# A change to a kernel

A Trainium2 kernel in raw Bass. Each change is traced through the code before it is run; then its result is given, and at the end why.

## The inputs

From the reference program:

~~~python
D_MODEL = 2048
BATCH = 1
SEQ = 512
DEPTH = 1
HEAD_DIM = 64
N_Q_HEADS = 16
N_KV_HEADS = 4
Q_PER_KV = N_Q_HEADS // N_KV_HEADS
ATTN_WIDTH = N_Q_HEADS * HEAD_DIM
KV_WIDTH = N_KV_HEADS * HEAD_DIM
WINDOW = 128
BLOCK = 128
ROPE_THETA = 500000.0
ROT_DIM = HEAD_DIM // 4
CONV_WIDTH = D_MODEL // 2
CONV_K = 3
N_MEM = 256
X_HEADS = 4
X_HEAD_DIM = 128
X_WIDTH = X_HEADS * X_HEAD_DIM
D_FF = -(-8 * D_MODEL // (3 * 256)) * 256
IN_SIZES = (ATTN_WIDTH, KV_WIDTH, KV_WIDTH, CONV_WIDTH, CONV_WIDTH, CONV_WIDTH, D_MODEL, D_MODEL)
IN_WIDTH = sum(IN_SIZES)
EPS = 1e-6
kernel_name = "hybrid_swa_sink_shortconv_gated_merge"
_drawn_inputs = setup_inputs
def setup_inputs(seed: int = 0) -> dict:
    key = jax.random.key(seed)
    ks = jax.random.split(key, 20)
    f32 = jnp.float32
    def nrm(k, shape, scale):
        return jax.random.normal(k, shape, f32) * scale
    L, D = DEPTH, D_MODEL
    return {
        "x": nrm(ks[0], (BATCH, SEQ, D), 1.0),
        "mem": nrm(ks[1], (BATCH, N_MEM, D), 1.0),
        "g_mix": 1.0 + nrm(ks[2], (L, D), 0.02),
        "w_in": nrm(ks[3], (L, D, IN_WIDTH), D ** -0.5),
        "conv_w": nrm(ks[4], (L, CONV_K, CONV_WIDTH), CONV_K ** -0.5),
        "sinks": nrm(ks[5], (L, N_Q_HEADS), 0.5),
        "w_attn_o": nrm(ks[6], (L, ATTN_WIDTH, D), ATTN_WIDTH ** -0.5),
        "w_conv_o": nrm(ks[7], (L, CONV_WIDTH, D), CONV_WIDTH ** -0.5),
        "w_out": nrm(ks[8], (L, D, D), D ** -0.5),
        "g_xattn": 1.0 + nrm(ks[9], (L, D), 0.02),
        "g_mem": 1.0 + nrm(ks[10], (L, D), 0.02),
        "w_xq": nrm(ks[11], (L, D, X_WIDTH), D ** -0.5),
        "w_xkv": nrm(ks[12], (L, D, 2 * X_WIDTH), D ** -0.5),
        "w_xo": nrm(ks[13], (L, X_WIDTH, D), X_WIDTH ** -0.5),
        "g_ffn": 1.0 + nrm(ks[14], (L, D), 0.02),
        "w_gate_up": nrm(ks[15], (L, D, 2 * D_FF), D ** -0.5),
        "w_down": nrm(ks[16], (L, D_FF, D), D_FF ** -0.5),
        "g_final": 1.0 + nrm(ks[17], (D,), 0.02),
    }
def setup_inputs(seed=0):
    import zlib
    import numpy as np
    out = dict(_drawn_inputs(seed))
    spreads = {}
    factors = {'g_mix': 2.914,
     'sinks': 64.0,
     'g_xattn': 8.0,
     'g_mem': 8.0,
     'g_ffn': 14.119,
     'g_final': 7.987}
    for name, (base, spread) in spreads.items():
        noise = np.random.default_rng([zlib.crc32(name.encode()), seed]).standard_normal(out[name].shape)
        drawn = base * np.exp(spread * noise) if base else spread * noise
        out[name] = __import__('jax').numpy.asarray(drawn.astype(out[name].dtype))
    for name, factor in factors.items():
        out[name] = (out[name] * factor).astype(out[name].dtype)
    return out
~~~

## The kernel

This version passes the check below. Parts that the changes do not touch are left out, as marked.

~~~python
from contextlib import ExitStack
from dataclasses import dataclass
import numpy as np
import concourse.bass as bass
from concourse import mybir
F32 = mybir.dt.float32
F32R = mybir.dt.float32r
ACT = mybir.ActivationFunctionType
ALU = mybir.AluOpType
P = 128
D = 2048
SEQ = 512
NMEM = 256
KT = D // P
TT = SEQ // P
MT = NMEM // P
HD = 64
NQ = 16
# ... lines 19 to 27 left out
XHD = 128
FF = -(-8 * D // (3 * 256)) * 256
# ... lines 30 to 33 left out
Q0 = 0
K0 = NQ * HD
CB0 = K0 + 2 * NKV * HD
CC0 = CB0 + CONV
CH0 = CC0 + CONV
# ... lines 39 to 45 stand in the diff
B_XK = B_XQ + KT
B_XV = B_XK + KT
B_XO = B_XV + KT
B_G0 = B_XO + 4 * XH
# ... lines 50 to 57 stand in the diff
G_XV = G_XK + 1
G_XO = G_XV + 1
G_G0 = G_XO + 4
G_U0 = G_G0 + 1
G_DOWN = G_U0 + 1
G_LAST = G_DOWN + 4
RAW = 4
# ... lines 65 to 78 left out
def product_counts(blocks):
# ... lines 80 to 82 left out
    return {p: 2 * n for n, p in enumerate(order)}, 2 * len(order)
@dataclass
class Stage:
# ... lines 86 to 97 left out
    lo: object
# ... lines 99 to 122 left out
def build(nc, x, mem, g_mix, w_in, conv_w, sinks, w_attn_o, w_conv_o, w_out, g_xattn, g_mem,
          w_xq, w_xkv, w_xo, g_ffn, w_gate_up, w_down, g_final, rope, out):
    with ExitStack() as ctx:
        def sem(name):
            return ctx.enter_context(nc.semaphore(name))
        KB = 1024
        base = -(-nc.sbuf_base // 32) * 32
        size = 200 * KB + 7552
        ctx.enter_context(nc.sbuf_tensor("arena", [P, size + base - nc.sbuf_base], mybir.dt.uint8))
# ... lines 132 to 134 left out
        h_hi, h_lo = h_both[:, 0, :, :], h_both[:, 1, :, :]
# ... lines 136 to 146 left out
        x_nat = at("x_nat", 128 * KB, [P, TT, D])
# ... lines 148 to 157 left out
        mem_t = at("mem_t", 128 * KB, [P, KT, 2, NMEM], F32R)
# ... lines 159 to 185 left out
        ident = at("ident", o, [P, P]); o += 512
# ... lines 187 to 195 left out
        rmem = at("rmem", o + 128, [P, MT])
        rtm2 = at("rtm2", o + 160, [P, MT])
# ... lines 198 to 203 left out
        gmix, gx, gm, gf = (par[:, KT * i:KT * i + KT] for i in range(4))
        assert o <= size, o
        snap_a = ssq[:, :].rearrange("p (a n) -> p a n", a=2)
        odd_h = [v[:, :, :].rearrange("p (k e) n -> p e k n", e=2) for v in (h_hi, h_lo)]
# ... lines 208 to 232 left out
        y_dram = nc.dram_tensor("branches_spilled", [KT, P, 2, SEQ], F32, kind="Internal").ap()
        mrg_dram = nc.dram_tensor("merged_spilled", [KT, P, SEQ], F32, kind="Internal").ap()
        bank = [ctx.enter_context(nc.psum_tensor(f"bank{i}", [P, 512], F32)) for i in range(8)]
        A, B = bank[0:4], bank[4:8]
        def banks(g):
# ... lines 238 to 243 stand in the diff
        s_x = [sem(f"x_loaded{t}") for t in range(TT)]
        s_prow = sem("gains_loaded")
        s_small = sem("rope_sinks_loaded")
        s_mem = sem("mem_loaded")
# ... lines 248 to 250 left out
        s_raw = [sem(f"raw_loaded{i}") for i in range(RAW)]
# ... lines 252 to 254 left out
        s_done = sem("bank_done")
        s_freed = sem("bank_freed")
# ... lines 257 to 259 left out
        s_xhi = sem("x_hi_ready")
        s_xlo = sem("x_lo_ready")
# ... lines 262 to 322 left out
        mix = Stage(0, KT, 4, G_OPROJ + 7, *regions(A, B), m_both,
                    *mix_slots, *block_sems)
        ffn = Stage(KT, BLOCKS, 0, G_U0, *regions(B, A), s_both,
# ... lines 326 to 355 left out
        @block.sync
        def _(sp):
            sp.dma_start(x_nat[:, 0, :], x[0, 0:P, :]).then_inc(s_x[0], 16)
            for i, g in enumerate((g_mix, g_xattn, g_mem, g_ffn)):
# ... lines 360 to 367 stand in the diff
                if i is None:
                    if n >= RAW:
                        sp.wait_ge(s_lo, free)
                    src = w[row:row + 256, col:col + 512].rearrange("(b p) n -> p b n", p=P)
                    sp.dma_start(raw[:, n % RAW, :, :], src).then_inc(s_raw[n % RAW], 16)
                else:
                    need = sp.to_reg(i * (2 * per) + free)
# ... lines 375 to 384 stand in the diff
            with sp.Fori(0, 2) as i:
                for g, col in enumerate((CC0, CH0, CB0)):
                    for c in range(KT // 2):
                        load(B_CONV // 2 + 8 * g, 24, i, c, wi, 256 * c, i * 512 + col)
# ... lines 389 to 391 left out
            def gate_load(b, q):
# ... lines 393 to 396 left out
                else:
                    sp.wait_ge(mix.lo, mix.number(("P7", "P4", "P3")[0 if q == 1 else 2 if q == 3 else 1], b - 2) + 2)
                col = (GA0, GC0)[q % 2] + b * P
                sp.dma_start(braw[b % 2][:, q, :, :], gates[q // 2][:, :, col:col + P]).then_inc(mix.raw[b % 2][q], 16)
# ... lines 401 to 416 left out
            for p in range(RAW):
                sp.wait_ge(mix.lo, mix.number("P7" if p == 1 else "P3" if p == 3 else "P4", KT - 2) + 2)
# ... lines 419 to 421 left out
            for p in range(RAW, 4 * KP):
# ... lines 423 to 437 left out
            def block_load(b, q):
# ... lines 439 to 445 left out
                else:
                    sp.wait_ge(ffn.lo, ffn.number(("P7", "P4", "P3")[0 if q == 1 else 2 if q == 3 else 1], b - 2) + 2)
                col = (4 + b) * P + FF * (q % 2)
                sp.dma_start(braw[b % 2][:, q, :, :], halves[q // 2][:, :, col:col + P]).then_inc(ffn.raw[b % 2][q], 16)
# ... lines 450 to 472 left out
            for p in range(RAW):
                sp.wait_ge(ffn.lo, ffn.number("P7" if p == 1 else "P3" if p == 3 else "P4", BLOCKS - 2) + 2)
# ... lines 475 to 501 left out
        def _(pool):
            pool.memset(ident[:, :], 0.0).then_inc(s_const0, 1)
# ... lines 504 to 516 left out
            def branch_spill(n):
                kind, c = divmod(n, 4)
                pool.wait_ge(s_freed, 4 * (G_OPROJ + n) + 4)
# ... lines 520 to 528 left out
            for i in range(2):
                pool.wait_ge(s_freed, 4 * (G_OPROJ + 7) + 2 * i + 2)
# ... lines 531 to 542 left out
            pool.dma_start(h_lo.bitcast(F32), x_dram[:, :, :]).then_inc(s_xld, 16)
# ... lines 544 to 554 left out
        def _(pe):
            def wait_block(b0, per, i, k):
                pe.wait_ge(s_lo, b0 + k + 1 + (i * per if i is not None else 0))
            def columns(bk, k, n, hi, lo, width=SEQ, wait_bank=None, first=0):
                s = (first + k) % SPL
                for j in range(4):
# ... lines 561 to 565 left out
                    pe.matmul(o_, w_hi[:, s, c], lo, start=False, stop=False)
                    mm = pe.matmul(o_, w_lo[:, s, c], hi, start=False, stop=(k == n - 1))
                    if k == n - 1:
                        mm.then_inc(s_done, 1)
                if k < n - 1:
# ... lines 571 to 577 stand in the diff
                    pe.matmul(bk[j][:, :], hi[:, c], w_hi[:, s, :], start=(k == 0), stop=False)
                    pe.matmul(bk[j][:, :], hi[:, c], w_lo[:, s, :], start=False, stop=False)
                    mm = pe.matmul(bk[j][:, :], lo[:, c], w_hi[:, s, :], start=False, stop=(k == n - 1))
                    if k == n - 1:
                        mm.then_inc(s_done, inc)
                if k < n - 1:
                    mm.then_inc(s_used, 1)
            def freed(g, per=0, i=None):
                return lambda j: pe.wait_ge(s_freed, 4 * (g - 2) + j + 1 + (i * per if i is not None else 0))
            def square_sums(bk, n):
                pe.wait_ge(s_sqa, n)
                for t in range(TT):
                    mm = pe.matmul(bk[:, t:t + 1], ssq[:, t * P:(t + 1) * P], ones[:, 0:1], start=True, stop=True)
                mm.then_inc(s_sum, 1)
            def broadcast_rstd(bk, n):
                pe.wait_ge(s_rcol, n)
                for t in range(TT):
                    mm = pe.matmul(bk[:, t * P:(t + 1) * P], rcol[:, t:t + 1].to_broadcast([P, P]), ident[:, :],
# ... lines 596 to 611 stand in the diff
                if m == 6:
                    pe.wait_ge(s_par, 1)
            def qkv_transposes(g, t):
                pe.wait_ge(s_stage, 4 * g + t + 1)
                src = stage[:, t, :, :].rearrange("p h d -> p (h d)") if g < 2 else kdup[:, t, :, :, :].rearrange("p h a d -> p (h a d)")
# ... lines 617 to 635 stand in the diff
                p, n = divmod(u, TT)
                c0 = 0 if n else P
                pe.wait_ge(s_qkv, 12)
                if u:
                    pe.wait_ge(s_sm, u)
                for e in range(2):
                    q, ks = slice(n * P, (n + 1) * P), slice((n - 1) * P + c0, (n + 1) * P)
                    pe.matmul((S0, S1)[e][:, c0:256], q_s[:, p, e, q], k_hi[:, p // 2, ks], start=True, stop=False)
                    mm = pe.matmul((S0, S1)[e][:, c0:256], q_s[:, p, e, q], k_lo[:, p // 2, ks], start=False, stop=True)
                mm.then_inc(s_s, 1)
            def probs_transposes(u):
# ... lines 647 to 652 left out
                for c in range(0 if n else 1, 2):
                    for e in range(2):
                        mm = pe.transpose(PT[:, (2 * c + e) * P:(2 * c + e + 1) * P],
                                          probs[:, u % 3, e, c * P:(c + 1) * P], ident[:, :])
                mm.then_inc(s_pT, 1)
            def heads(u):
# ... lines 659 to 663 left out
                for c in range(c0, 2):
                    v_h, v_l = (v[:, n - 1 + c, p // 2, :, :].rearrange("p a d -> p (a d)") for v in (v_hi, v_lo))
                    for v, pt in ((v_h, pt_hi), (v_h, pt_lo), (v_l, pt_hi)):
                        mm = pe.matmul(O[:, 0:256], v, pt[:, c, :, :].rearrange("p e q -> p (e q)"), start=first,
                                       stop=(c == 1 and v is v_l))
                        first = False
                mm.then_inc(s_o, 1)
            for g in range(6):
                for k in range(KT):
                    wait_block(B_CONV + KT * g, 0, None, k)
                    if g == 0 and k == 0:
                        pe.wait_ge(s_qkv, 8)
                    def wb(j):
                        if g:
                            pe.wait_ge(s_freed, 4 * (G_CONV + g - 1) + j + 1)
                    columns(B, k, KT, h_hi[:, k, :], h_lo[:, k, :], wait_bank=wb)
# ... lines 680 to 691 left out
            for n in range(8):
                g = G_OPROJ + n
                src = attn_t if n < 4 else conv_t
                for k in range(CT):
# ... lines 696 to 698 left out
                    columns(banks(g), k, CT, src[:, k, 0, :], src[:, k, 1, :], wait_bank=freed(g))
            def product(st, name, b):
# ... lines 701 to 758 left out
                for half in range(2):
                    pe.wait_ge(st.lo, n + half + 1)
                    for q in range(4):
                        _, u_h = operand(st, name, 4 * half + q)
                        mm = pe.matmul(r[:, 1, :], st.slot_lo[st.slot(n + half)][:, q, :], u_h, start=False,
                                       stop=(half == 1 and q == 3), skip_group_check=on)
                    mm.then_inc(st.used, 1)
# ... lines 766 to 782 left out
            for c in range(4):
                for k in range(KT):
# ... lines 785 to 788 left out
                    columns(banks(G_WOUT + c), k, KT, src[:, 0, :], src[:, 1, :], wait_bank=blocks_freed(mix, c) if c < 2 else freed(G_WOUT + c))
            for k in range(KT):
                wait_block(B_XQ, 0, None, k)
                pe.wait_ge(s_hlo, k + 1)
                columns(banks(G_XQ), k, KT, h_hi[:, k, :], h_lo[:, k, :], wait_bank=freed(G_XQ))
                if k == 9:
                    square_sums(B[0], KT)
                if k == 12:
                    broadcast_rstd(B[0], 2)
                if 10 <= k < 14:
                    for m in range(2 * (k - 10), 2 * (k - 10) + 2):
                        kg, t = divmod(m, MT)
                        if m == 0:
                            pe.wait_ge(s_mn, MT)
                        if m >= 3:
                            pe.wait_ge(s_mtlo, m - 2)
                        for q in range(4):
                            mm = pe.transpose(B[1 + m % 3][:, q * P:(q + 1) * P],
                                              mem_n[:, t, (4 * kg + q) * P:(4 * kg + q + 1) * P], ident[:, :])
                        mm.then_inc(s_mT, 1)
            for k in range(KT):
# ... lines 810 to 813 left out
                columns(banks(G_XK), k, KT, mem_t[:, k, 0, :], mem_t[:, k, 1, :], width=NMEM)
            def x_scores(u):
# ... lines 816 to 820 left out
                pe.matmul(B[u % 4][:, 0:NMEM], xq_t[:, h, t * P:(t + 1) * P], kx[:, h, :],
                          start=True, stop=True).then_inc(s_xs, 1)
            def x_transposes(h):
                for c in range(MT):
                    if h:
                        pe.wait_ge(s_xpt, 2 * (h - 1) + c + 1)
                    else:
                        pe.wait_ge(s_freed, 4 * G_XQ + 3 + c)
                    for t in range(TT):
                        pe.wait_ge(s_xp, TT * h + t + 1)
                        mm = pe.transpose(A[2 + c][:, t * P:(t + 1) * P], px[:, TT * h + t, c * P:(c + 1) * P], ident[:, :])
# ... lines 832 to 838 stand in the diff
                    if u % TT == TT - 1:
                        x_transposes(u // TT)
            for h in range(XH):
                if h == 0:
                    pe.wait_ge(s_freed, 4 * G_XV + 4)
                pe.wait_ge(s_xpt, 2 * h + 2)
                for c in range(MT):
                    mm = pe.matmul(B[h][:, :], vx[:, c, h * XHD:(h + 1) * XHD], pt_x[:, h, c, :],
                                   start=(c == 0), stop=(c == MT - 1))
                mm.then_inc(s_xoo, 1)
            for c in range(4):
                for k in range(XH):
# ... lines 851 to 857 left out
                    columns(banks(G_XO + c), k, XH, xo_t[:, k, 0, :], xo_t[:, k, 1, :], wait_bank=wb)
            def hidden(g, b, per_g, per_b, i, norm=False):
                for k in range(KT):
# ... lines 861 to 863 left out
                    columns(banks(g), k, KT, h_hi[:, k, :], h_lo[:, k, :], wait_bank=freed(g, per_g, i))
                    if norm and k == 12:
                        square_sums(A[0], 2 * KT)
                    if norm and k == 14:
                        broadcast_rstd(A[0], 3)
# ... lines 869 to 872 left out
            for hh in range(2):
                for c in range(4):
                    g = G_DOWN + 4 * hh + c
                    b0 = B_DOWN + HH * (4 * hh + c)
                    free = blocks_freed(ffn, c) if hh == 0 and c < 2 else freed(g)
                    for k in range(HH):
# ... lines 879 to 883 left out
                        columns(banks(g), k, HH, act[:, 0, :], act[:, 1, :], wait_bank=free, first=b0)
            FB = banks(G_LAST)
            square_sums(FB[0], 3 * KT)
            for m in range(TT * 4):
                t, kg = divmod(m, 4)
                bk = bank[(m + 1) % 8] if FB is A else bank[(m + 5) % 8]
# ... lines 890 to 895 left out
                for q in range(4):
                    mm = pe.transpose(bk[:, q * P:(q + 1) * P], acc[:, 4 * kg + q, t * P:(t + 1) * P], ident[:, :])
                mm.then_inc(s_fT, 1)
        @block.scalar
        def _(act):
            def hi(b0, g, k, gain=None, per=0, gper=0, i=None):
                n = (b0 + k) // 2
                s = (b0 + k) % SPL
                if k % 2 == 0:
                    act.wait_ge(s_raw[n % RAW], 16 * (n // RAW + 1) + (i * (2 * per) if i is not None else 0))
                if k == SPL - 1 and g:
                    act.wait_ge(s_done, 4 * g + (i * (4 * gper) if i is not None else 0))
# ... lines 908 to 911 left out
                nc.scalar.activation(w_hi[:, s, :], raw[:, n % RAW, (b0 + k) % 2, :], ACT.Copy, scale=sc).then_inc(s_hi, 1)
            def group(b0, g, n, gain=None, per=0, gper=0, i=None, after=None):
                for k in range(n):
                    hi(b0, g, k, gain, per, gper, i)
                    if after and n > 4 and 4 <= k < 8:
                        after(k - 4)
# ... lines 918 to 928 stand in the diff
                    act.wait_ge(s_par, 1)
            def root(n, dst, var):
                act.wait_ge(s_var, n)
                nc.scalar.activation(dst, var, ACT.Sqrt).then_inc(s_root, 1)
            def qk_hi(g, t):
                act.wait_ge(s_tr, 4 * g + t + 1)
                src, ts = banks(g)[t][:, :].rearrange("p (k q) -> p k q", k=4), slice(t * P, (t + 1) * P)
                if g < 2:
                    for e in range(2):
                        r = slice(HD * e, HD * e + HD)
                        last = nc.scalar.activation(q_s[r, 4 * g:4 * g + 4, e, ts], src[r], ACT.Copy)
                else:
                    nc.scalar.activation(k_hi[:, :, ts], src, ACT.Copy)
# ... lines 942 to 959 stand in the diff
                act.wait_ge(s_sm, u + 1)
                for e in range(2):
                    nc.scalar.activation(probs[:, r, e, c0:256], probs[:, r, e, c0:256], ACT.Exp, bias=s[:, 1, e:e + 1],
                                         accum_out=s[:, 2, e:e + 1])
                nc.scalar.activation(s[:, 3, :], s[:, 4, :], ACT.Exp).then_inc(s_e, 1)
            def probs_out(u):
# ... lines 966 to 969 left out
                nc.scalar.activation(pt_hi[:, c0:2, :, :].rearrange("p c e q -> p (c e q)"),
                                     PT_[:, 256 * c0:512], ACT.Copy).then_inc(s_pthi, 1)
            def heads_hi(u):
                p, n = divmod(u, TT)
                act.wait_ge(s_o, u + 1)
                for e in range(2):
                    r = slice(HD * e, HD * e + HD)
                    last = nc.scalar.activation(attn_t[r, p, 0, n * P:(n + 1) * P], O_[r, e * P:(e + 1) * P], ACT.Copy)
                last.then_inc(s_ohi, 1)
            PT_, O_ = A[2], A[3]
            for g in range(6):
                for k in range(KT):
                    hi(B_CONV + KT * g, G_CONV + g, k, gmix)
                    if g == 0 and 10 <= k < 14:
                        qk_hi(2, k - 10)
                    if g == 3 and 8 <= k < 12:
                        act.wait_ge(s_freed, 4 * (G_CONV + 2) + k - 7)
                        nc.scalar.activation(conv_t[:, k - 8, 0, :], tile4[:, k - 8, :], ACT.Copy).then_inc(s_chi, 1)
# ... lines 988 to 995 left out
            def conv_hi(j):
                act.wait_ge(s_freed, 4 * (G_CONV + 5) + j + 1)
                nc.scalar.activation(conv_t[:, 4 + j, 0, :], tile4[:, j, :], ACT.Copy).then_inc(s_chi, 1)
# ... lines 999 to 1003 left out
            def branch_out(n, j):
# ... lines 1005 to 1010 left out
                act.wait_ge(s_done, 4 * g + j + 1)
                nc.scalar.activation(tile4[:, j, :], banks(g)[j][:, :], ACT.Copy).then_inc(s_freed, 1)
            def mixer_hi(t):
# ... lines 1014 to 1016 left out
                nc.scalar.activation(u_pair[:, t, 0:n, 0, :], acc[:, t, 0:n * TH].rearrange("p (a n) -> p a n", a=n), ACT.Copy).then_inc(s_uhi, 1)
# ... lines 1018 to 1021 left out
            def combination12_hi(c):
                for i in range(2):
                    act.wait_ge(s_msf, 4 * c + i + 1)
                    nc.scalar.activation(m_both[i][:, 2 * c:2 * c + 2, 0, :], combination_pairs(c)[i], ACT.Copy).then_inc(s_mshi, 1)
            def combination3_hi(c):
                act.wait_ge(s_used, B_OPROJ + 7 * CT + 4 - (G_OPROJ + 7))
                nc.scalar.activation(m_both[2][:, 2 * c:2 * c + 2, 0, :], combination_pairs(c)[2], ACT.Copy).then_inc(s_mshi, 1)
            def combination4_hi(c):
                act.wait_ge(s_done, 4 * (G_OPROJ + 7) + 4)
                nc.scalar.activation(m_both[3][:, 2 * c:2 * c + 2, 0, :], combination_pairs(c)[3], ACT.Copy).then_inc(s_mshi, 1)
            def block_hi(st, name, b):
                for half in range(2):
# ... lines 1034 to 1039 left out
                    elif s == SPL - 1 or st is ffn:
                        act.wait_ge(s_done, 4 * st.last_group + 4)
# ... lines 1042 to 1046 left out
                    nc.scalar.activation(st.slot_hi[s], weights(name, b)[:, 4 * half:4 * half + 4, :], ACT.Copy).then_inc(st.hi, 1)
            def copy_p1(st, b):
# ... lines 1049 to 1051 left out
                nc.scalar.activation(snap_a, st.reg_a[b % 2], ACT.Copy).then_inc(st.ca, 1)
            def copy_p1_p6(st, b):
# ... lines 1054 to 1060 left out
                nc.scalar.activation(snap_b[:, :, :], st.reg_a[b % 2], ACT.Copy).then_inc(st.cb, 1)
            def copy_p1_p6_p7(st, b):
# ... lines 1063 to 1067 left out
                nc.scalar.activation(snap_c[:, :, :], st.reg_a[b % 2], ACT.Copy).then_inc(st.cc, 1)
            def gate_second(st, b):
# ... lines 1070 to 1076 left out
                nc.scalar.activation(gate_t[:, b % 2, :, TH:SEQ], st.reg_a[b % 2], ACT.Copy).then_inc(st.g2, 1)
# ... lines 1078 to 1083 left out
            def merged_hi(k):
                act.wait_ge(s_mld[k // 4 if k < 12 else k - 9], 16)
                nc.scalar.activation(merged_place(k)[:, 0, :], merged_place(k)[:, 1, :].bitcast(F32), ACT.Copy).then_inc(s_mhi, 1)
# ... lines 1087 to 1137 left out
            def h_part(t, src):
# ... lines 1139 to 1143 left out
                nc.scalar.activation(h_hi[:, t % KT, :], src, ACT.Copy, scale=sc).then_inc(s_hhi, 1)
# ... lines 1145 to 1166 left out
            def mem_hi(m):
                kg, t = divmod(m, MT)
                act.wait_ge(s_mT, m + 1)
                nc.scalar.activation(mem_t[:, 4 * kg:4 * kg + 4, 0, t * P:(t + 1) * P],
                                     B[1 + m % 3][:, :].rearrange("p (k q) -> p k q", k=4), ACT.Copy).then_inc(s_mthi, 1)
            def rbc_out(bk, n):
                act.wait_ge(s_rT, n)
                nc.scalar.activation(rbc[:, :], bk[:, :], ACT.Copy).then_inc(s_rbc, 1)
# ... lines 1175 to 1194 left out
            def probs_after(k):
                for u in x_units(k - 8):
                    if u % TT == TT - 1:
                        h = u // TT
                        for c in range(MT):
                            act.wait_ge(s_xpT, 2 * h + c + 1)
                            nc.scalar.activation(pt_x[:, h, c, :], A[2 + c][:, :], ACT.Copy).then_inc(s_xpt, 1)
# ... lines 1202 to 1209 left out
            act.wait_ge(s_done, 4 * G_XV + 4)
            nc.scalar.activation(vx[:, 1, :], banks(G_XV)[1][:, :], ACT.Copy).then_inc(s_freed, 2)
            hi(B_XO, G_XO, XH - 1)
            probs_after(KT + XH - 1)
            for h in range(XH):
                act.wait_ge(s_xoo, h + 1)
                nc.scalar.activation(xo_t[:, h, 0, :], B[h][:, :], ACT.Copy).then_inc(s_xohi, 1)
# ... lines 1217 to 1220 left out
            def ffn_input(t):
# ... lines 1222 to 1224 left out
                nc.scalar.activation(acc[:, t, :], acc[:, t, :], ACT.Copy, scale=gf[:, t:t + 1]).then_inc(s_u, 1)
            def combination_hi(c):
                for n, i in enumerate((0, 2, 1, 3)):
                    act.wait_ge(s_sf, 4 * c + n + 1)
                    nc.scalar.activation(s_hi_[i][:, 2 * c:2 * c + 2, :], s_f_[i][:, 2 * c:2 * c + 2, :], ACT.Copy).then_inc(s_shi, 1)
# ... lines 1230 to 1238 left out
            def hidden_hi(h):
                n = place(h)
                act.wait_ge(s_hld[h % 8], 16 * (h // 8 + 1))
                nc.scalar.activation(PLACES[n][:, 0, :], PLACES[n][:, 1, :].bitcast(F32), ACT.Copy).then_inc(s_ahi, 1)
            def second_tokens(t):
                if t < KT - 1:
                    act.wait_ge(s_used, B_U0 + t + 1 - G_U0)
                else:
                    act.wait_ge(s_done, 4 * G_U0 + 4)
                nc.scalar.activation(h_both[:, 1, t, 0:TH], h_both[:, 0, t, TH:SEQ], ACT.Copy).then_inc(s_t2, 1)
# ... lines 1249 to 1316 left out
        def _(dve):
# ... lines 1318 to 1322 left out
            def rsqrt(n, dst, var, tmp, total):
                nc.vector.tensor_scalar(var, total, 1.0 / D, EPS, ALU.mult, ALU.add).then_inc(s_var, 1)
                dve.wait_ge(s_root, n)
                link(nc.vector.reciprocal(dst, dst))
                link(nc.vector.tensor_tensor(tmp, dst, dst, ALU.mult))
                link(nc.vector.tensor_tensor(tmp, tmp, var, ALU.mult))
                link(nc.vector.tensor_scalar(tmp, tmp, -0.5, 1.5, ALU.mult, ALU.add))
                return nc.vector.tensor_tensor(dst, dst, tmp, ALU.mult)
            def lo(b0, per, i, k, g=None):
                n = (b0 + k) // 2
                s = (b0 + k) % SPL
                dve.wait_ge(s_hi, b0 + k + 1 + (i * per if i is not None else 0))
                src = raw[:, n % RAW, (b0 + k) % 2, :]
                if g is None:
                    nc.vector.tensor_tensor(w_lo[:, s, :], src, w_hi[:, s, :], ALU.subtract).then_inc(s_lo, 1)
                else:
                    nc.vector.scalar_tensor_tensor(w_lo[:, s, :], src, g[:, k:k + 1], w_hi[:, s, :],
                                                   ALU.mult, ALU.subtract).then_inc(s_lo, 1)
            def group(b0, n, g=None, per=0, i=None, after=None):
                for k in range(n):
                    lo(b0, per, i, k, g)
                    if after and n > 4 and 3 <= k < 7:
                        after(k - 3)
                if after and n <= 4:
                    for j in range(4):
                        after(j)
            def out_of(g, j, per=0, i=None):
# ... lines 1350 to 1361 stand in the diff
                sin = cs[:, t, 1, :].unsqueeze(1).to_broadcast([P, nh, HALF])
                r = rtmp
                nc.vector.tensor_tensor(r[:, 0, 0:nh, :], t1, cos, ALU.mult)
                nc.vector.tensor_tensor(r[:, 1, 0:nh, :], t2, sin, ALU.mult)
                nc.vector.tensor_tensor(r[:, 2, 0:nh, :], t2, cos, ALU.mult)
                link(nc.vector.tensor_tensor(r[:, 3, 0:nh, :], t1, sin, ALU.mult))
# ... lines 1368 to 1380 stand in the diff
                    link(rotate(stage[:, t, 0:NKV, :], NKV, t))
                    for a in range(2):
                        last = nc.vector.tensor_copy(kdup[:, t, :, a, :], stage[:, t, 0:NKV, :])
# ... lines 1384 to 1389 stand in the diff
                    dve.wait_ge(s_rcol, 1)
                    dve.wait_ge(s_small, 32)
                    link(nc.vector.tensor_scalar(nsnk[:, :], snk[:, :], -1.0, None, ALU.mult))
            dve.wait_ge(s_rT, 1)
            nc.vector.tensor_copy(rbc[:, :], B[0][:, :]).then_inc(s_rbc, 1)
            def qk_lo(g, t):
                dve.wait_ge(s_qhi, 4 * g + t + 1)
                src, ts = banks(g)[t][:, :].rearrange("p (k q) -> p k q", k=4), slice(t * P, (t + 1) * P)
# ... lines 1398 to 1403 left out
                    nc.vector.tensor_tensor(k_lo[:, :, ts], src, k_hi[:, :, ts], ALU.subtract)
                    for a in range(2):
                        last = nc.vector.tensor_tensor(v_lo[:, t, :, a, :], stage[:, t, NKV:2 * NKV, :], v_hi[:, t, :, a, :],
                                                       ALU.subtract)
# ... lines 1408 to 1414 stand in the diff
                        qk_lo(g - 1, k - 11)
            def masked(u):
                p, n = divmod(u, TT)
                s, c0 = st_a[:, u % 4], 0 if n else P
# ... lines 1419 to 1421 left out
                for e in range(2):
                    ins = nc.vector.tensor_tensor_reduce(out=probs[:, u % 3, e, c0:256], in0=A[e][:, c0:256], in1=mask[:, c0:256],
# ... lines 1424 to 1426 left out
                link(nc.vector.scalar_tensor_tensor(s[:, 1, :], s[:, 0, :], -1.0, nsnk[:, 2 * p:2 * p + 2], ALU.mult, ALU.min))
                nc.vector.tensor_tensor(s[:, 4, :], s[:, 1, :], snk[:, 2 * p:2 * p + 2], ALU.add).then_inc(s_sm, 1)
            def normalised(u):
# ... lines 1430 to 1433 left out
                for e in range(2):
                    ins = nc.vector.tensor_scalar(probs[:, u % 3, e, c0:256], probs[:, u % 3, e, c0:256], s[:, 5, e:e + 1], None, ALU.mult)
                ins.then_inc(s_p, 1)
            def probs_lo(u):
                dve.wait_ge(s_pthi, u + 1)
                c0 = 0 if u % TT else 1
                nc.vector.tensor_tensor(pt_lo[:, c0:2, :, :].rearrange("p c e q -> p (c e q)"), A[2][:, 256 * c0:512],
                                        pt_hi[:, c0:2, :, :].rearrange("p c e q -> p (c e q)"), ALU.subtract).then_inc(s_pts, 1)
            def heads_lo(u):
                p, n = divmod(u, TT)
                dve.wait_ge(s_ohi, u + 1)
                for e in range(2):
                    r = slice(HD * e, HD * e + HD)
                    q = slice(n * P, (n + 1) * P)
                    ins = nc.vector.tensor_tensor(attn_t[r, p, 1, q], A[3][r, e * P:(e + 1) * P], attn_t[r, p, 0, q], ALU.subtract)
                ins.then_inc(s_olo, 1)
            def c_out(g, j):
                done(G_CONV + g, j)
                nc.vector.tensor_tensor(tile4[:, j, :], B[j][:, :], rbc[:, :], ALU.mult).then_inc(s_freed, 1)
            def c_more(g, j):
                dve.wait_ge(s_freed, 4 * (G_CONV + g) + j + 1)
                link(nc.vector.tensor_tensor(tile4[:, j, :], tile4[:, j, :], rbc[:, :], ALU.mult))
            def v_out(g, j):
                done(G_CONV + g, j)
                nc.vector.tensor_tensor(v_c[:, j, :], B[j][:, :], tile4[:, j, :], ALU.mult).then_inc(s_freed, 1)
            def taps(g, j, first):
# ... lines 1460 to 1464 left out
                if first:
                    dve.wait_ge(s_freed, 4 * (G_CONV + g) + j + 1)
# ... lines 1467 to 1471 left out
            def y_out_(g, j):
                done(G_CONV + g, j)
                nc.vector.tensor_tensor(tile4[:, j, :], B[j][:, :], tile4[:, j, :], ALU.mult).then_inc(s_freed, 1)
# ... lines 1475 to 1508 left out
            def gate_out(g, per=0, i=None):
                def f(j):
# ... lines 1511 to 1513 left out
                    nc.vector.tensor_tensor(tile4[:, j, :], banks(g)[j][:, :], rbc[:, :], ALU.mult).then_inc(s_freed, 1)
                return f
            def x_sum(t):
                nc.vector.tensor_tensor(acc[:, t, :], h_hi[:, t, :], h_lo[:, t, :], ALU.add).then_inc(s_xsum, 1)
            def mixer_input(t):
                dve.wait_ge(s_xsp[t // 4], 16)
                nc.vector.scalar_tensor_tensor(acc[:, t, :], acc[:, t, :], gmix[:, t:t + 1], rbc[:, :],
                                               ALU.mult, ALU.mult).then_inc(s_xu, 1)
# ... lines 1522 to 1526 left out
            def mixer_combinations(c):
                dve.wait_ge(s_ulo, 4 * c + 4)
                dve.wait_ge(s_done, 4 * (G_OPROJ + 3) + 4)
# ... lines 1530 to 1545 left out
            def block_lo(st, name, b):
                for half in range(2):
# ... lines 1548 to 1550 left out
                    nc.vector.tensor_tensor(st.slot_lo[s], weights(name, b)[:, 4 * half:4 * half + 4, :], st.slot_hi[s],
                                            ALU.subtract).then_inc(st.lo, 1)
            def sum_x1(st, b):
                dve.wait_ge(st.raw[b % 2][1], 16 * ((st.base + b) // 2 + 1))
                dve.wait_ge(st.lo, st.number("P1", b) + 2)
                w = braw[b % 2]
                nc.vector.tensor_tensor(w[:, 0, :, :], w[:, 0, :, :], w[:, 1, :, :], ALU.add).then_inc(st.x1, 1)
            def sum_x2(st, b):
                dve.wait_ge(st.raw[b % 2][3], 16 * ((st.base + b) // 2 + 1))
                dve.wait_ge(st.lo, st.number("Q5", b) + 2)
# ... lines 1561 to 1566 left out
            def sum_x4(st, b):
                dve.wait_ge(st.lo, st.number("P6", b) + 2)
# ... lines 1569 to 1603 left out
            def attention_gated(b):
# ... lines 1605 to 1607 left out
                nc.vector.tensor_tensor(g, g, ybuf[:, 0, :], ALU.mult).then_inc(s_gy, 1)
            def conv_gated(b):
                dve.wait_ge(s_sg2, b + 1)
                u = up_t[:, b % 2, 0, :]
                nc.vector.tensor_tensor(u, u, ybuf[:, 1, :], ALU.mult).then_inc(s_uy, 1)
# ... lines 1613 to 1692 left out
            def h_sum(g, t, dst):
                j = t % 4
                done(g, j)
                if t < KT:
                    dve.wait_ge(s_xld, 16)
                    nc.vector.tensor_tensor(dst, banks(g)[j][:, :], h_lo[:, t, :].bitcast(F32), ALU.add).then_inc(s_freed, 1)
                    return
                nc.vector.tensor_tensor(dst, banks(g)[j][:, :], h_hi[:, t % KT, :], ALU.add).then_inc(s_freed, 1)
                dve.wait_ge(s_freed, 4 * g + j + 1)
                nc.vector.tensor_tensor(dst, dst, h_lo[:, t % KT, :], ALU.add).then_inc(s_hs, 1)
            def h_part(t, src):
                dve.wait_ge(s_hhi, t + 1)
                if t < KT:
                    nc.vector.tensor_tensor(h_lo[:, t, :], src, h_hi[:, t, :], ALU.subtract).then_inc(s_hlo, 1)
                else:
                    nc.vector.scalar_tensor_tensor(h_lo[:, t - KT, :], src, gf[:, t - KT:t - KT + 1], h_hi[:, t - KT, :],
                                                   ALU.mult, ALU.subtract).then_inc(s_hlo, 1)
# ... lines 1710 to 1724 left out
            for c in range(1, 4):
                for k in range(KT):
                    lo(B_WOUT + KT * c, 0, None, k)
                    wout_after(c - 1, k)
                    if c == 3 and k == 12:
                        dve.wait_ge(s_ssm, MT)
                        link(rsqrt(2, rmem[:, :], rtm2[:, :], rtp[:, 0:MT], ssm[:, :]))
                    if c == 3 and k >= 14:
                        t = k - 14
                        nc.vector.tensor_scalar(mem_n[:, t, :], mem_n[:, t, :], rmem[:, t:t + 1], None, ALU.mult).then_inc(s_mn, 1)
# ... lines 1735 to 1738 left out
            def mem_lo(m):
# ... lines 1740 to 1742 left out
                nc.vector.tensor_tensor(mem_t[:, ks, 1, ts], B[1 + m % 3][:, :].rearrange("p (k q) -> p k q", k=4),
                                        mem_t[:, ks, 0, ts], ALU.subtract).then_inc(s_mtlo, 1)
# ... lines 1745 to 1752 left out
            def xq_out(j):
# ... lines 1754 to 1756 left out
                nc.vector.tensor_tensor(xq_t[:, j, :], banks(G_XQ)[j][:, :], rbc[:, :], ALU.mult).then_inc(s_freed, 1)
            def kx_out(j):
                done(G_XK, j)
                nc.vector.tensor_copy(kx[:, j, :], banks(G_XK)[j][:, 0:NMEM]).then_inc(s_freed, 1)
            def x_max(u):
                dve.wait_ge(s_xs, u + 1)
                link(nc.vector.tensor_reduce(st_x[:, 0, u:u + 1], B[u % 4][:, 0:NMEM], mybir.AxisListType.X, ALU.max))
                nc.vector.tensor_scalar(st_x[:, 1, u:u + 1], st_x[:, 0, u:u + 1], -(XHD ** -0.5), None, ALU.mult).then_inc(s_xm, 1)
            def x_norm(u):
                dve.wait_ge(s_xe, u + 1)
                link(nc.vector.reciprocal(st_x[:, 3, u:u + 1], st_x[:, 2, u:u + 1]))
                nc.vector.tensor_scalar(px[:, u, :], px[:, u, :], st_x[:, 3, u:u + 1], None, ALU.mult).then_inc(s_xp, 1)
# ... lines 1769 to 1789 left out
            nc.vector.tensor_copy(vx[:, 0, :], banks(G_XV)[0][:, :]).then_inc(s_freed, 2)
            lo(B_XO, 0, None, XH - 1)
            for h in range(XH):
                dve.wait_ge(s_xohi, h + 1)
                nc.vector.tensor_tensor(xo_t[:, h, 1, :], B[h][:, :], xo_t[:, h, 0, :], ALU.subtract).then_inc(s_xolo, 1)
# ... lines 1795 to 1848 left out
            def first_hidden(j):
# ... lines 1850 to 1853 left out
                nc.vector.tensor_tensor(u, banks(G_U0)[j][:, :], rbc[:, :], ALU.mult).then_inc(s_freed, 1)
                dve.wait_ge(s_freed, 4 * G_U0 + j + 1)
                nc.vector.tensor_tensor(u, u, tile4[:, j, :], ALU.mult).then_inc(s_upp, 1)
            def gate_scaled(b):
                dve.wait_ge(ffn.gf, KT + b + 1)
                g = gate_t[:, b % 2, 0, :]
                nc.vector.tensor_tensor(g, g, rbc[:, :], ALU.mult).then_inc(s_gn, 1)
            def up_scaled(b):
                dve.wait_ge(ffn.uf, KT + b + 1)
                u = up_t[:, b % 2, 0, :]
                nc.vector.tensor_tensor(u, u, rbc[:, :], ALU.mult).then_inc(s_un, 1)
            def hidden_out(b):
# ... lines 1866 to 1868 left out
                nc.vector.tensor_tensor(u, u, gate_t[:, b % 2, 0, :], ALU.mult).then_inc(s_upp, 1)
# ... lines 1870 to 1925 left out
            def down_out(c):
                def f(j):
# ... lines 1928 to 1931 left out
                    nc.vector.tensor_tensor(acc[:, t, :], acc[:, t, :], banks(G_DOWN + c)[j][:, :], ALU.add).then_inc(s_freed, 1)
# ... lines 1933 to 1947 left out
            def last_sum(t):
                g, j = G_LAST + t // 4, t % 4
                done(g, j)
                nc.vector.tensor_tensor(acc[:, t, :], acc[:, t, :], banks(g)[j][:, :], ALU.add).then_inc(s_freed, 1)
# ... lines 1952 to 1994 left out
~~~

## The check

Each version is built for the chip and then run in the instruction-level simulator with its race detector on. The run must end, and the outputs must be finite and agree with the reference within bounds. A version can fail by a data race, a semaphore race, a deadlock, NaN or inf, wrong values, a read of memory that it has not written, or a refusal by the build. The simulator fills memory that was never written with NaN and refuses most reads of bytes that still belong to an earlier tile.

## Change 1, to the kernel above

~~~diff
--- before.py
+++ after.py
@@ -39,7 +39,7 @@
 GA0 = CH0 + CONV
 GC0 = GA0 + D
 B_QKV = 0
-B_CONV = B_QKV + 3 * KT
+B_CONV = B_QKV + 4 * KT
 B_OPROJ = B_CONV + 6 * KT
 B_WOUT = B_OPROJ + 8 * CT
 B_XQ = B_WOUT + 4 * KT
@@ -50,8 +50,8 @@
 B_U0 = B_G0 + KT
 B_DOWN = B_U0 + KT
 G_QKV = 0
-G_CONV = 3
-G_OPROJ = 9
+G_CONV = 4
+G_OPROJ = G_CONV + 6
 G_WOUT = G_OPROJ + 8
 G_XQ = G_WOUT + 4
 G_XK = G_XQ + 1
@@ -238,6 +238,11 @@
             if g < G_OPROJ:
                 return B if g >= G_CONV or g == 1 else A
             return A if g % 2 else B
+        X_STEPS = {7: (8, 9), 8: (10, 11), 11: (12, 13), 12: (14, 15)}
+        def x_bank(m):
+            return bank[m] if m < 8 else B[m % 4]
+        def x_before(m):
+            return m - 3
         def regions(X, Y):
             return [[bk[:, :].rearrange("p (a n) -> p a n", a=2) for bk in pair]
                     for pair in ((X[0], X[3]), (X[1], Y[0]), (X[2], Y[1]))]
@@ -360,8 +365,9 @@
                 sp.dma_start(prow[KT * i:KT * i + KT, :], g.rearrange("l (k p) -> (l k) p", p=P)).then_inc(s_prow, 16)
             sp.dma_start(prow[4 * KT:4 * KT + TAPS * CT, :],
                          conv_w.rearrange("l t (k p) -> (l t k) p", p=P)).then_inc(s_prow, 16)
-            for t in range(1, TT):
+            def x_load(t):
                 sp.dma_start(x_nat[:, t, :], x[0, t * P:(t + 1) * P, :]).then_inc(s_x[t], 16)
+            x_load(1)
             def load(n0, per, i, c, w, row, col):
                 n = n0 + c
                 free = 2 * (n - RAW) + 2
@@ -375,10 +381,14 @@
                     src = w[bass.ds(row, 256), bass.ds(col, 512)].rearrange("(b p) n -> p b n", p=P)
                     sp.dma_start(raw[:, n % RAW, :, :], src).wait_op(s_lo, need, "sem-ge").then_inc(s_raw[n % RAW], 16)
             wi, wc, wa, wo = w_in[0], w_conv_o[0], w_attn_o[0], w_out[0]
-            for g, col in enumerate((Q0, Q0 + 512, K0)):
+            for g, col in enumerate((Q0, Q0, Q0 + 512, K0)):
                 for c in range(KT // 2):
                     load(B_QKV // 2 + 8 * g, 0, None, c, wi, 256 * c, col)
-                    if g == 0 and c == RAW - 1:
+                    if g == 0 and c == 2:
+                        x_load(2)
+                    if g == 0 and c == 4:
+                        x_load(3)
+                    if g == 0 and c == 6:
                         sp.dma_start(cs[:, :, :, :].rearrange("p t a e -> p t (a e)"),
                                      rope.rearrange("(t p) e -> p t e", p=P)).then_inc(s_small, 16)
                         sp.dma_start(snk[:, :], sinks.partition_broadcast(P)[:, 0, :]).then_inc(s_small, 16)
@@ -571,7 +581,7 @@
                     mm.then_inc(s_used, 1)
             def rows(bk, k, n, hi, lo, tiles, inc, wait_bank=None):
                 s = k % SPL
-                for j in range(tiles):
+                for j in tiles:
                     if k == 0 and wait_bank:
                         wait_bank(j)
                     c = slice(j * P, (j + 1) * P)
@@ -596,16 +606,18 @@
                                    start=True, stop=True)
                 mm.then_inc(s_rT, 1)
             pe.wait_ge(s_const, 3)
-            for m in range(TT * 4):
+            def x_transposes(m):
                 t, kg = divmod(m, 4)
                 if kg == 0:
                     pe.wait_ge(s_x[t], 16)
                 if m >= 8:
-                    pe.wait_ge(s_xlo, m - 7)
+                    pe.wait_ge(s_xlo, x_before(m))
                 for q in range(4):
                     k = 4 * kg + q
-                    mm = pe.transpose(bank[m % 8][:, q * P:(q + 1) * P], x_nat[:, t, k * P:(k + 1) * P], ident[:, :])
+                    mm = pe.transpose(x_bank(m)[:, q * P:(q + 1) * P], x_nat[:, t, k * P:(k + 1) * P], ident[:, :])
                 mm.then_inc(s_xT, 1)
+            for m in range(8):
+                x_transposes(m)
                 if m == 3:
                     pe.wait_ge(s_prow, 80)
                     pe.transpose(bank[7][:, 0:88], prow[:, :], ident[0:88, 0:88]).then_inc(s_parT, 1)
@@ -617,19 +629,26 @@
                 for q in range(4):
                     mm = pe.transpose(banks(g)[t][:, q * P:(q + 1) * P], src[:, q * P:(q + 1) * P], ident[:, :])
                 mm.then_inc(s_tr, 1)
-            for g in range(3):
+            for g in range(2):
                 for k in range(KT):
                     wait_block(B_QKV + KT * g, 0, None, k)
-                    if g == 0 and k == 0:
-                        pe.wait_ge(s_xlo, 16)
+                    if k == 0:
+                        pe.wait_ge(s_xlo, 8 * g + 8)
+                    rows(A, k, KT, h_hi[:, k, :], h_lo[:, k, :], (2 * g, 2 * g + 1), 2)
+                    if g == 0 and k in X_STEPS:
+                        for m in X_STEPS[k]:
+                            x_transposes(m)
+                    if g == 1 and k == 13:
+                        broadcast_rstd(B[0], 1)
+            for g in (1, 2):
+                for k in range(KT):
+                    wait_block(B_QKV + KT * (g + 1), 0, None, k)
                     if g == 1 and k == 0:
                         pe.wait_ge(s_rbc, 1)
                     if g == 2 and k == 0:
                         pe.wait_ge(s_qkv, 4)
-                    rows(banks(g), k, KT, h_hi[:, k, :], h_lo[:, k, :], TT, 1)
-                    if g == 0 and k == 13:
-                        broadcast_rstd(B[0], 1)
-                    if g and 6 <= k < 10:
+                    rows(banks(g), k, KT, h_hi[:, k, :], h_lo[:, k, :], range(TT), 1)
+                    if 6 <= k < 10:
                         qkv_transposes(g - 1, k - 6)
             S0, S1, PT, O = A
             def scores(u):
@@ -832,7 +851,7 @@
                     mm.then_inc(s_xpT, 1)
             for k in range(KT):
                 wait_block(B_XV, 0, None, k)
-                rows(banks(G_XV), k, KT, mem_t[:, k, 0, :], mem_t[:, k, 1, :], MT, 2, wait_bank=freed(G_XV))
+                rows(banks(G_XV), k, KT, mem_t[:, k, 0, :], mem_t[:, k, 1, :], range(MT), 2, wait_bank=freed(G_XV))
                 for u in x_units(k):
                     x_scores(u)
                 for u in x_units(k - 4):
@@ -918,11 +937,13 @@
                 if after and n <= 4:
                     for j in range(4):
                         after(j)
-            for m in range(TT * 4):
+            def x_hi(m):
                 t, kg = divmod(m, 4)
                 act.wait_ge(s_xT, m + 1)
                 nc.scalar.activation(h_hi[:, 4 * kg:4 * kg + 4, t * P:(t + 1) * P],
-                                     bank[m % 8][:, :].rearrange("p (k q) -> p k q", k=4), ACT.Copy).then_inc(s_xhi, 1)
+                                     x_bank(m)[:, :].rearrange("p (k q) -> p k q", k=4), ACT.Copy).then_inc(s_xhi, 1)
+            for m in range(8):
+                x_hi(m)
                 if m == 4:
                     act.wait_ge(s_parT, 1)
                     nc.scalar.activation(par[:, :], bank[7][:, 0:88], ACT.Copy).then_inc(s_par, 1)
@@ -942,18 +963,21 @@
                     for a in range(2):
                         last = nc.scalar.activation(v_hi[:, t, :, a, :], stage[:, t, NKV:2 * NKV, :], ACT.Copy)
                 last.then_inc(s_qhi, 1)
-            for g in range(3):
+            for g in range(4):
                 for k in range(KT):
                     hi(B_QKV + KT * g, G_QKV + g, k, gmix)
-                    if g == 0 and 4 <= k < 8:
+                    if g == 0 and k - 3 in X_STEPS:
+                        for m in X_STEPS[k - 3]:
+                            x_hi(m)
+                    if g == 1 and 4 <= k < 8:
                         if k > 4:
                             act.wait_ge(s_ssx, k - 4)
                         nc.scalar.activation(x_sq[:, :], x_nat[:, k - 4, :], ACT.Square,
                                              accum_out=ssx[:, k - 4:k - 3]).then_inc(s_ssx, 1)
-                    if g == 0 and k == 10:
+                    if g == 1 and k == 10:
                         root(1, rcol[:, :], rtm[:, :])
-                    if g and 10 <= k < 14:
-                        qk_hi(g - 1, k - 10)
+                    if g >= 2 and 10 <= k < 14:
+                        qk_hi(g - 2, k - 10)
             def exps(u):
                 r, n = u % 3, u % TT
                 s, c0 = st_a[:, u % 4], 0 if n else P
@@ -1350,12 +1374,14 @@
                 dve.wait_ge(s_freed, 4 * g + j + 1 + (i * per if i is not None else 0))
             def done(g, j, per=0, i=None):
                 dve.wait_ge(s_done, 4 * g + j + 1 + (i * per if i is not None else 0))
-            for m in range(TT * 4):
+            def x_lo(m):
                 t, kg = divmod(m, 4)
                 dve.wait_ge(s_xhi, m + 1)
                 sl = (slice(None), slice(4 * kg, 4 * kg + 4), slice(t * P, (t + 1) * P))
-                nc.vector.tensor_tensor(h_lo[sl], bank[m % 8][:, :].rearrange("p (k q) -> p k q", k=4), h_hi[sl],
+                nc.vector.tensor_tensor(h_lo[sl], x_bank(m)[:, :].rearrange("p (k q) -> p k q", k=4), h_hi[sl],
                                         ALU.subtract).then_inc(s_xlo, 1)
+            for m in range(8):
+                x_lo(m)
             def rotate(v, nh, t):
                 t1, t2 = v[:, :, 0:HALF], v[:, :, HALF:ROT]
                 cos = cs[:, t, 0, :].unsqueeze(1).to_broadcast([P, nh, HALF])
@@ -1368,13 +1394,19 @@
                 nc.vector.tensor_tensor(t1, r[:, 0, 0:nh, :], r[:, 1, 0:nh, :], ALU.subtract)
                 return nc.vector.tensor_tensor(t2, r[:, 2, 0:nh, :], r[:, 3, 0:nh, :], ALU.add)
             def qkv_out(g, t):
-                done(g, t)
+                if g:
+                    done(G_QKV + g + 1, t)
+                else:
+                    dve.wait_ge(s_done, 4 * G_QKV + 2 * t + 2)
                 if g:
                     dve.wait_ge(s_tr, 4 * (g - 1) + t + 1)
                 ps = banks(g)[t]
                 nc.vector.tensor_scalar(stage[:, t, :, :].rearrange("p h d -> p (h d)"), ps[:, :], rcol[:, t:t + 1],
-                                        None, ALU.mult).then_inc(s_freed, 1)
-                out_of(g, t)
+                                        None, ALU.mult).then_inc(s_freed, 1 if g else 2)
+                if g:
+                    out_of(G_QKV + g + 1, t)
+                else:
+                    dve.wait_ge(s_freed, 4 * G_QKV + 2 * t + 2)
                 if g < 2:
                     rotate(stage[:, t, :, :], 8, t).then_inc(s_stage, 1)
                 else:
@@ -1384,6 +1416,11 @@
                     last.then_inc(s_stage, 1)
             for k in range(KT):
                 lo(B_QKV, 0, None, k, gmix)
+                if k - 3 in X_STEPS:
+                    for m in X_STEPS[k - 3]:
+                        x_lo(m)
+            for k in range(KT):
+                lo(B_QKV + KT, 0, None, k, gmix)
                 if k == 9:
                     dve.wait_ge(s_ssx, TT)
                     rsqrt(1, rcol[:, :], rtm[:, :], rtp[:, :], ssx[:, :]).then_inc(s_rcol, 1)
@@ -1408,7 +1445,7 @@
                 last.then_inc(s_qkv, 1)
             for g in (1, 2):
                 for k in range(KT):
-                    lo(B_QKV + KT * g, 0, None, k, gmix)
+                    lo(B_QKV + KT * (g + 1), 0, None, k, gmix)
                     if 3 <= k < 7:
                         qkv_out(g - 1, k - 3)
                     if 11 <= k < 15:
~~~

### Trace

1. The diff, in order:
- `B_CONV` 48 to 64; `G_CONV` 3 to 4; `G_OPROJ` 9 to 10, with every later `B_` and `G_` derived from them.
- `X_STEPS`, `x_bank`, `x_before` are new; `banks(g)` stays as it was.
- SP: x tiles 2 and 3, then the rope and sinks, load later; the Q0 weights load twice.
- PE: `rows` takes a tile iterable; transposes 8 to 15 move into the first pass; group 0 becomes two passes into A[0:2] and A[2:4].
- `G_XV` passes `range(MT)`.
- ACT: `x_hi` is split the same way, squares and root move to pass 1, `qk_hi` shifts.
- DVE: `x_lo` is split, `qkv_out` gets new counts, the weight base shifts by one pass.

2. Is a bank reused too early by the moved transposes? m=8 goes to B[0] = bank[4], last holding m=4, and waits `s_xlo >= 5`, which is `x_lo(4)` done. m=11 goes to bank[7] and waits 8. m=12 goes to B[0], last holding m=8, and waits 9; m=15 waits 12. Each wait names exactly the last reader, so it closes.

3. Can those waits form a ring? PE issues m=8,9 after rows k=7. ACT reaches `x_hi(8)` after `hi(10)`, and DVE reaches `x_lo(8)` after `lo(10)`. PE k=11 needs `s_lo >= 12`, which sits behind `x_lo(9)`, which needs only the transposes issued at k=7. m=12 at k=11 needs `s_xlo >= 9`, from DVE step 10. m=14 at k=12 needs 11, from DVE step 11. ACT k=15 needs the transposes of PE k=12. The slot waits of `hi` stand in left-out lines, but every edge printed points backward.

4. Are the x tiles there? `x_load(2)` follows load c=2, with no wait. `x_load(3)` follows c=4, which waits `s_lo >= 2`. m=12 waits `s_x[3] >= 16`. The small loads follow c=6, which waits `s_lo >= 6`; DVE waits `s_small >= 32` in a later pass. Closed.

5. Do the pass counts add up? Pass 0 runs tiles (0, 1) with inc 2, so `s_done` goes 2, 4; pass 1 goes 6, 8. `qkv_out(0, t)` waits 2t+2: 2, 4, 6, 8. It frees 2 each, reaching 8, and reads back 2t+2. The next group waits `done(2, t)`: 9 to 12, and frees to 9 to 12. `s_used` gains 15 per pass, matching one per non-final k. Pass 0 waits `s_xlo >= 8`, which covers tokens 0 to 255; pass 1 waits 16, covering all. `broadcast_rstd(B[0], 1)` comes after that wait, so m=12's reader is finished. Counts agree.

6. The raw slots: `B_CONV // 2` was 24 and is 32, both multiples of `RAW` = 4. The block numbers stay multiples of 16, so `s = k % SPL` in `rows` keeps matching the `(b0 + k) % SPL` of the writers. This closes.

7. What does the shift of `G_OPROJ` do to the banks? `banks(g)` for g at or above `G_OPROJ` is `return A if g % 2 else B`. Before: group 9 is odd, so A, after six conv groups all in B. Now `G_OPROJ` = 10 is even, so B. The conv groups are 4 to 9, all in B. So group 9 and group 10 stand in the same four banks back to back.

8. Does PE wait for group 9's reader? The output projection uses `wait_bank=freed(g)`, which is `s_freed >= 4 * (g - 2) + j + 1`. For g=10, j=0 that is 33; for j=3, 36. Those are the frees of group 8. Group 9's bank B[0] is freed by `y_out_(5, 0)`, which raises `s_freed` from 36 to 37. The wait is one group short.

9. Can another wait order it? PE's k=0 step needs the weight block, `s_lo >= B_OPROJ + 1` = 161. DVE produces that with `lo(k=0)`; in the printed DVE `group` helper, the `after` callback that drains the previous group runs at `3 <= k < 7`, after it. ACT's slot waits name `s_done` and `s_used`, not the frees of group 9. `src` for n=0 is `attn_t`, not `conv_t`, so the data operand brings no link to `y_out_`. Lines 696 to 698 and the conv loop's tail are left out, and a wait there could close this one place.

10. What happens there? PE's first `start=True` matmul of group 10 writes B[0] with `s_freed` at 36. DVE's `nc.vector.tensor_tensor(tile4[:, j, :], B[j][:, :], tile4[:, j, :], ALU.mult)` for group 9 only waits `s_done >= 37`. Nothing printed orders that read against the write. The Trainium skill's PSUM page says that TensorE writing and VectorE reading one bank and quadrant at once is a collision, with no arbitration by the chip.

11. Does the flipped parity also touch places fully printed? `G_WOUT` is 18, `G_XQ` is 22, so `banks(G_XQ)` is B, where it was group 21 in A. During that group, at k=9, `square_sums(B[0], KT)` writes B[0] columns 0 to 3 with `start=True`, and k=12 writes all of B[0] by `broadcast_rstd`. At k=10 to 13 the memory transposes write B[1] to B[3]. All four hold the open xq accumulation. ACT then reads B[1 + m % 3] in `mem_hi` and copies the broadcast out, while PE goes on accumulating k=11 and later into the same banks. `mem_hi(0)` waits only `s_mT >= 1`, and PE's `columns` for k=11 waits nothing of `s_mthi`. That is a second unordered pair, without help from any left-out wait on frees, and the xq sums are destroyed as well.

12. Do the later parts follow the parity? The final transposes do (`if FB is A`). `x_transposes(h)` still writes A[2 + c] on `4 * G_XQ + 3 + c`, and `regions(A, B)` stays fixed. The fixed `regions(A, B)` is a further fault of the same cause, met later.

13. Weighing: the new first passes hold. The flip of the alternating bank rule is the fault. It is met first at group 10, where PE overwrites B while DVE still owes the reads of conv group 9, and surely by the xq group. Values would be wrong too, but the race detector reports the unordered PSUM accesses before outputs are compared. The forecast is a data race.

Verdict before the run: it fails with a data race (chance of passing: 3 in 100).

### Result

The version failed with a data race.

~~~text
PsumBankConflict: PSUM bank conflict (core 0): DVE READ(bank4) and the earlier PE WRITE(bank4) both use PSUM bank 4, partitions 0-31, and nothing orders them: the earlier instruction is PE instruction #2256 and engine DVE is only synchronized with PE instructions through #2253.
Prior Instruction I-4315 :  PE Matmult out=[dt.float32@bank4_set:[[512, 128], [1, 512]]] in=[dt.float32r@attn_t_70_set:[[8192, 128], [1, 512]], dt.float32r@w_lo_52_set:[[2048, 128], [1, 128]]] start_tensor_calc=False stop_tensor_calc=False tile_size=(128, 128) tile_position=(0, 0) 
Current Instruction I-24746 : DVE TensorTensor wait:S[bank_done]>=37 out=[dt.float32@tile4_100_set:[[2048, 128], [1, 512]]] in=[dt.float32@bank4_set:[[512, 128], [1, 512]], dt.float32@tile4_100_set:[[2048, 128], [1, 512]]] op=AluOpType.mult  update:S[bank_freed]++1
~~~

## Trying a fix

Steps 7, 8 and 10 found this: group 10 follows group 9 in bank4, so DVE's read waiting `bank_done` >= 37 is unordered with PE's matmul #2256. The repair here is to restore alternation beginning with A at `G_OPROJ`; one rule cures step 11's xq group too.

~~~diff
--- before.py
+++ after.py
@@ -238,5 +238,5 @@
             if g < G_OPROJ:
                 return B if g >= G_CONV or g == 1 else A
-            return A if g % 2 else B
+            return B if (g - G_OPROJ) % 2 else A
         X_STEPS = {7: (8, 9), 8: (10, 11), 11: (12, 13), 12: (14, 15)}
         def x_bank(m):
~~~

Group 10 returns to A, group 11 takes B behind the frees of group 9, and `G_XQ` = 22 takes A, clear of the B transposes. `G_LAST` keeps its old banks too. The extra pass adds 4 to `s_done`, 4 to `s_freed` and 15 to `s_used`, matching the shifted bases. The remaining risk is an absolute number or another parity in left-out lines; the run already reached group 10, so a pass is likely. Chance of passing: 90 in 100.

The patched version passed the check.

The run confirms the single rule in `banks(g)`: the patched version passed in the simulator and was not run on a chip. The patch cures the fault and adds no wait. It keeps all that change 1 set out to do, and gives up no overlap. The step 11 case was not run alone; the same rule puts `G_XQ` in A, and no other printed place needs mending.

## Why change 1 failed

The deciding rule is in the code. `return A if g % 2 else B` ties banks to absolute parity, while `freed(g)` waits for a free of group g - 2, which is safe only if neighbouring groups alternate. Before the change group 9 was the first projection and stood in A, next to the last conv group in B.

A chip could meet this fault too: by the Trainium skill's PSUM page, a TensorE write against a VectorE read in one bank and quadrant at the same time raises `PSUM_COLLISION`.

The trace in hindsight. Steps 7 and 8 decided it, and they hold.

The result settles the doubt in step 9: neither the left-out lines 696 to 698 nor the conv loop's tail orders the pair.

Step 11's second fault, `banks(G_XQ)` in B, was not reached by the failing run. Its accumulation being overwritten by `square_sums(B[0], KT)` follows from printed lines; its unordered pair rests on left-out lines: those of `columns`, and the ACT and DVE loops, where `mem_hi(0)` might stand ahead of the weight block that PE waits for at k=11. The patched version lacks it, since 22 - 10 is even and gives A. Step 12's further fault was not reached either. Step 3's slot waits rested on left-out lines, and the patched version, which keeps that order, shows no deadlock.

To carry over. When a change inserts a group ahead of others whose PSUM banks are picked by group-number parity, recompute the bank set at the seam and at every place with hard-coded banks. Check that the `g - 2` free wait still names the last reader of that bank.
